# A change to a kernel

A Trainium2 kernel in raw Bass. Each change is traced through the code before it is run; then its result is given, and at the end why.

## The inputs

From the reference program:

~~~python
D_MODEL = 2048
BATCH = 1
SEQ = 256
DEPTH = 1
HEAD_DIM = 128
MIX_WIDTH = D_MODEL
NSA_HEADS = MIX_WIDTH // 2 // HEAD_DIM
NSA_KV_GROUPS = 2
NSA_HPG = NSA_HEADS // NSA_KV_GROUPS
MOBA_HEADS = MIX_WIDTH // 2 // HEAD_DIM
CMP_LEN = 32
CMP_STRIDE = 16
CMP_HIDDEN = HEAD_DIM
SEL_LEN = 64
SEL_TOPK = 16
WINDOW = 512
MOBA_BLOCK = 256
MOBA_TOPK = 3
D_FF = 4 * D_MODEL
ROPE_THETA = 10000.0
EPS = 1e-6
NSA_Q_CHUNK = 64
MOBA_Q_CHUNK = 16
NSA_Q_W = NSA_HEADS * HEAD_DIM
NSA_KV_W = NSA_KV_GROUPS * HEAD_DIM
NSA_GATE_W = 3 * NSA_HEADS
MOBA_W = MOBA_HEADS * HEAD_DIM
IN_WIDTHS = (NSA_Q_W,) + (NSA_KV_W,) * 6 + (NSA_GATE_W, MOBA_W, MOBA_W, MOBA_W)
IN_COLS = sum(IN_WIDTHS)
CHUNK = 64
Q_BLOCK = 128
SB_HEAD_DIM = 128
SB_WIDTH = D_MODEL // 4
SB_HEADS = SB_WIDTH // SB_HEAD_DIM
FOX_HEAD_DIM = 128
FOX_WIDTH = D_MODEL // 4
FOX_HEADS = FOX_WIDTH // FOX_HEAD_DIM
RWKV_HEAD_DIM = 64
RWKV_WIDTH = D_MODEL // 2
RWKV_HEADS = RWKV_WIDTH // RWKV_HEAD_DIM
DECAY_LORA = 64
def setup_inputs(seed=0):
    out = dict(first_inputs(seed))
    for name, value in second_inputs(seed + 1).items():
        if name != "x":
            out[name + "_2"] = value
    return out
def setup_inputs(seed=0):
    import zlib
    import numpy as np
    out = dict(_drawn_inputs(seed))
    spreads = {}
    factors = {'pre_norm_mix': 2.926,
     'cmp_k_pos': 8.0,
     'pre_norm_ffn': 2.689,
     'post_norm_ffn': 2.793,
     'rwkv_a0_2': 2.833,
     'rwkv_k_k_2': 47.485,
     'rwkv_ln_w_2': 2.933,
     'rwkv_ln_b_2': 32.023,
     'cmp_v_pos': 8.0}
    for name, (base, spread) in spreads.items():
        noise = np.random.default_rng([zlib.crc32(name.encode()), seed]).standard_normal(out[name].shape)
        drawn = base * np.exp(spread * noise) if base else spread * noise
        out[name] = __import__('jax').numpy.asarray(drawn.astype(out[name].dtype))
    for name, factor in factors.items():
        out[name] = (out[name] * factor).astype(out[name].dtype)
    return out
~~~

## The kernel

This version passes the check below. Parts that the changes do not touch are left out, as marked.

~~~python
from contextlib import ExitStack
import numpy as np
import concourse.bass as bass
from concourse import mybir
F32 = mybir.dt.float32
F32R = mybir.dt.float32r
ACT = mybir.ActivationFunctionType
ALU = mybir.AluOpType
AX = mybir.AxisListType
P = 128
D = 2048
T = 256
KT = D // P
TT = T // P
DH = 128
D_FF = 4 * D
# ... lines 17 to 20 left out
STEP_K = 4
GC = 512
GT = GC // P
RAW, SPLIT = 4, 2
FRONT = 3
CMP_LEN, CMP_STRIDE = 32, 16
NCMP = (T - CMP_LEN) // CMP_STRIDE + 1
NSA_H, GROUPS = 8, 2
QN, KC, VC, VS, VW, KS, KW, QM, KM, VM = 0, 8, 10, 12, 14, 16, 18, 20, 24, 28
MHALF = 12
PROJ1 = 44
GATES = 3 * NSA_H
# ... lines 33 to 51 left out
        self.at, self.flat, self.columns = {}, flat, columns
        t = lin = g = 0
        for name, groups, spg in layers:
# ... lines 55 to 63 left out
        L = self.at[name]
        return L["groups"] if name in self.flat else max(2, RAW // L["spg"])
    def block(self, name, r, s):
        before = self.columns.get(name, ())
        return r * self.at[name]["spg"] + s + sum(before[:r]) + (min(s, before[r]) if r < len(before) else 0)
def first_consts():
    pos = np.arange(T, dtype=np.float32)
# ... lines 71 to 89 left out
    before = same & (i[:, None] < i[None, :])
# ... lines 91 to 97 left out
def build_program(nc, a):
    layers = [("front", FRONT, 4), ("w_in", PROJ1 // GT - FRONT, 4), ("w_o", 4, 4),
              ("up_0", 8, 4), ("down_0", 4, 8), ("up_1", 8, 4), ("down_1", 4, 8),
              ("w_in2", PROJ2 // GT, 4), ("gates2", 12, 4), ("branch", 4, 4), ("w_out2", 4, 4),
              ("up2_0", 8, 4), ("down2_0", 4, 8), ("up2_1", 8, 4), ("down2_1", 4, 8)]
    WIN_ADA = [(0, 1, 0, 1), (2, 3, 1, 4)] + [(1, 1, 1, 1)] * 6
    WO_ADA = [(0, 0, 0, 0), (1, 1, 1, 1), (1, 1, 1, 1), (2, 1, 1, 0)]
    UP_ADA = (0, 4, 4, 4, 4, 0, 0, 0)
    L = Layers(layers, ("front", "w_in", "w_o", "up_0"), {"up_0": UP_ADA})
    NFRONT, NWIN, NWO = 32, 36, 12
# ... lines 108 to 116 stand in the diff
    w_up2, w_down2 = matrix(a["w_mlp_up_2"]), matrix(a["w_mlp_down_2"])
    weights = {"w_o": (matrix(a["w_o"]), 0, 0), "up_0": (w_up, 0, 0), "up_1": (w_up, 0, D_FF // 2),
               "down_0": (w_down, 0, 0), "down_1": (w_down, HT, 0),
               "w_in2": (matrix(a["w_in_2"]), 0, 0), "gates2": (matrix(a["w_gates_2"]), 0, 0),
               "w_out2": (matrix(a["w_out_2"]), 0, 0), "up2_0": (w_up2, 0, 0), "up2_1": (w_up2, 0, D_FF // 2),
               "down2_0": (w_down2, 0, 0), "down2_1": (w_down2, HT, 0)}
    top = [16512]
    def at(name, shape, dt, offset):
        return nc.alloc_sbuf_tensor_at(name, shape, dt, offset=offset)
# ... lines 126 to 136 left out
    raw = new("raw", [P, RAW, STEP_K, GC])
# ... lines 138 to 155 left out
    R0 = 229368 // 32 * 32 - 84 * 1024
    NC1 = 2 * T + 2 * TT * NCMP
    c1 = at("c1", [P, NC1], F32, B0)
# ... lines 159 to 169 left out
    sqo = at("sqo", [P, TT, GC], F32, R0 + 80 * 1024)
# ... lines 171 to 173 left out
    K1 = 1024
    proj = at("proj", [P, PROJ1, T], F32, R0)
    yf = at("yf", [P, 2, GT, T], F32, R0)
    x_f = at("x_f", [P, KT, T], F32, R0 + 52 * K1)
    std = at("std", [P, T], F32, R0 + 68 * K1)
    gwL = at("gwL", [P, KT, GATES], F32R, R0 + 69 * K1)
    ada_acc, ada_acc2 = at("ada_acc", [P, 2, 2, GC], F32, R0 + 76 * K1), at("ada_acc2", [P, 2, 2, GC], F32, B0)
    adas = [at(f"ada{n}", [P, STEP_K, GC], F32, o_)
            for n, o_ in enumerate((*(R0 + (20 + 8 * n) * K1 for n in range(4)), X0, X0 + 8 * K1))]
    assert B0 + 8 * K1 <= R0
# ... lines 184 to 193 stand in the diff
    pcmp = at("pcmp", [P, TT, 4, NCMP], F32, R0 + 70 * K1)
    gate = at("gate", [P, TT, GATES], F32, R0 + 71 * K1)
    posk = at("posk", [P, 2, CMP_LEN], F32, R0 + 71 * K1 + 256)
    cw2 = at("cw2", [P, 2, P], F32, R0 + 71 * K1 + 512)
    chid = at("chid", [P, 2, GROUPS * NCMP], F32, R0 + 71 * K1 + 1536)
    kcT = at("kcT", [P, GROUPS * NCMP], F32, R0 + 71 * K1 + 1792)
    vc = at("vc", [NCMP, GROUPS, P], F32, R0 + 73 * K1)
# ... lines 201 to 203 left out
    gw = at("gw", [P, KT, GATES], F32, SW0)
# ... lines 205 to 256 left out
    ps = nc.alloc_psum_tensor("ps", [P, 8, 512], F32)
    def flat(ap):
        return ap.rearrange("p a b -> p (a b)")
# ... lines 260 to 269 left out
    with ExitStack() as ctx:
        def sem(name):
            return ctx.enter_context(nc.semaphore(name))
        raw_in = [sem(f"raw_in{s}") for s in range(RAW)]
        wh_ready, wl_ready, step_done = sem("wh_ready"), sem("wl_ready"), sem("step_done")
        ada_in = [sem(f"ada_in{n}") for n in range(6)]
        ada_sum, ada_rows, mod_out = sem("ada_sum"), sem("ada_rows"), sem("mod_out")
        evacuated, coef_ready = sem("evacuated"), sem("coef_ready")
        consts_in, x_in, c1_in = sem("consts_in"), sem("x_in"), sem("c1_in")
        c_in, csig_ready, x_spill, x_tok_in = sem("c_in"), sem("csig_ready"), sem("x_spill"), sem("x_tok_in")
# ... lines 280 to 286 left out
        dve_chain, act_chain, pool_chain = sem("dve_chain"), sem("act_chain"), sem("pool_chain")
        gw_in, gw_hi, gw_lo, gate_done, gate_ready = (sem(n) for n in ("gw_in", "gw_hi", "gw_lo", "gate_done", "gate_ready"))
        swap_in, rope_cos, roped, pos_in = (sem("swap_c_in"), sem("swap_q_in")), sem("rope_cos"), sem("roped"), sem("pos_in")
        vT_done, vtok_ready = sem("vT_done"), sem("vtok_ready")
        cmp_in, xc_ready, cmp_sum, cmp_sig, cmp_hid, cmp_kv, cmp_ready = (
            sem(n) for n in ("cmp_in", "xc_ready", "cmp_sum", "cmp_sig", "cmp_hid", "cmp_kv", "cmp_ready"))
        scores, masked, exped, weight, probs_ready = (
            sem(n) for n in ("scores", "masked", "exped", "weight", "probs_ready"))
        pT_done, pT_ready, pv_done, oH_ready, oL_ready = (
            sem(n) for n in ("pT_done", "pT_ready", "pv_done", "oH_ready", "oL_ready"))
# ... lines 297 to 357 left out
        def lin(name, i, r, s=0):
            l, U = L[name], L.unroll(name)
            return l["l0"] + r * l["spg"] + s + i * (U * l["spg"])
# ... lines 361 to 383 left out
        def column_of(r):
            return GT * r if r < 2 else 20 + 8 * ((r - 2) % 3) + 4 * ((r - 2) // 3)
        rope_units = [(KC, 2, 3), (KS, 4, 5), (0, 4, 6), (4, 4, 7), (QM, 4, 8), (KM, 4, 9), (QM + MHALF, 4, 11), (KM + MHALF, 4, 12)]
# ... lines 387 to 390 left out
        for name in L.order:
            if name.startswith("up"):
                up_groups_before[name] = L[name]["g0"] - seen_up
                seen_up += L[name]["groups"]
        block = ctx.enter_context(nc.Block())
        @block.sync
        def _(sp):
            sp.dma_start(cvec[:, :], a["c"]).then_inc(c_in, 16)
            sp.dma_start(b_ada[:, :, :], a["b_ada"]).then_inc(consts_in, 16)
            sp.dma_start(common[:, :], a["common"]).then_inc(consts_in, 16)
            sp.dma_start(vecs[:, :, :], a["vecs"]).then_inc(consts_in, 16)
            def ada_block(j):
                if ada_before[j] >= 0:
# ... lines 404 to 445 stand in the diff
                    return
                for r in range(L[name]["groups"]):
                    for s in range(L[name]["spg"]):
                        if L.block(name, r, s) == j - RAW:
                            sp.wait_ge(wl_ready, RAW + lin(name, 0, r, s) + 1)
                        elif s < UP_ADA[r] and L.block(name, r, s) + 1 == j - RAW:
                            sp.wait_ge(ada_sum, STEP_K * (up_ada(r, s)[2] + 1))
            def flat_stream(name):
                w, k0, n0 = weights[name]
                for r in range(L[name]["groups"]):
                    for s in range(L[name]["spg"]):
                        j = L.block(name, r, s)
# ... lines 458 to 472 stand in the diff
            def stream(name):
                l, U = L[name], L.unroll(name)
                w, k0, n0 = weights[name]
                def body(i, r):
                    for s in range(l["spg"]):
                        slot, _ = raw_loads(name, i, r, s)
                        sp.wait_ge(wl_ready, lin(name, i, r, s) + 1)
                        sp.dma_start(raw[:, slot, :, :],
# ... lines 481 to 487 stand in the diff
            sp.wait_ge(ada_sum, STEP_K * 6 * KT)
            sp.dma_start(c2[:, :], a["c2"]).then_inc(c2_in, 16)
            sp.dma_start(rwv[:, :], a["rwv"]).then_inc(c2_in, 16)
            stream("w_in2")
            sp.wait_ge(y_ready, 4 * (XB + 1))
            sp.dma_start(a["out"].rearrange("(p r) t -> p (r t)", p=P), x[:, :, :].rearrange("p a f -> p (a f)")).then_inc(x_out, 16)
# ... lines 494 to 505 left out
            def branch_loads(i, r):
                for s, (w, k) in enumerate(((wa, 0), (wb, 0), (wc, 0), (wc, STEP_K))):
                    slot, _ = raw_loads("branch", i, r, s)
                    sp.wait_ge(wl_ready, lin("branch", i, r, s) + 1)
                    sp.dma_start(raw[:, slot, :, :], w[:, k:k + STEP_K, bass.ds(r * GC + i * (2 * GC), GC)]
                                 ).then_inc(raw_in[slot], 16)
# ... lines 512 to 514 left out
            for c in range(KT // GT):
                sp.wait_ge(outT_ready, c + 1)
                sp.dma_start(matrix(a["out"])[:, GT * c:GT * (c + 1), :], out_f[:, GT * c:GT * (c + 1), :]).then_inc(out_sem, 16)
            sp.wait_ge(out_sem, 16 * (KT // GT))
        @block.scalar
        def _(act):
            act.sem_inc(gstd_ready, 1)
            chain = Chain(act, act_chain)
            def split(name, i, r, s):
                slot, count = raw_loads(name, i, r, s)
                act.wait_ge(raw_in[slot], count)
                act.wait_ge(step_done, lin(name, i, r, s) + 1)
                nc.scalar.activation(wH[:, s % SPLIT if L[name]["spg"] > 1 else r % SPLIT, :, :], raw[:, slot, :, :],
                                     ACT.Copy).then_inc(wh_ready, 1)
# ... lines 529 to 546 left out
            def copy_to(dst, func=ACT.Copy):
                def evac(name, i, r):
                    act.wait_ge(step_done, SPLIT + lin(name, i, r, L[name]["spg"] - 1) + 1)
# ... lines 550 to 552 left out
            def square_relu(name, i, r):
                act.wait_ge(step_done, SPLIT + lin(name, i, r, L[name]["spg"] - 1) + 1)
# ... lines 555 to 560 left out
                nc.scalar.activation(flat(hidH[:, bass.ds(GT * r + i * (GT * L.unroll(name)), GT), :]), hid[:, :],
                                     ACT.Copy).then_inc(hidH_ready, 1)
            def out_tokens(name, i, r):
                act.wait_ge(step_done, SPLIT + lin(name, i, r, L[name]["spg"] - 1) + 1)
                nc.scalar.activation(o[:, :, bass.ds(GC * r + i * (GC * L.unroll(name)), GC)], ps[:, acc(name, r):acc(name, r) + 2, :],
                                     ACT.Copy).then_inc(evacuated, 1)
            def token_squares(name, i, r):
                act.wait_ge(step_done, SPLIT + lin(name, i, r, L[name]["spg"] - 1) + 1)
# ... lines 569 to 578 left out
            def take_rows(m, dst):
                act.wait_ge(rows_done, m + 1)
                nc.scalar.activation(dst[:, :], ps[:, 4:8, :].rearrange("p a b -> p (a b)"), ACT.Copy).then_inc(rows_ready, 1)
# ... lines 582 to 602 left out
            act.wait_ge(x_in, 16)
# ... lines 604 to 608 left out
            for n in range(2 * (KT // GT)):
                t, c = n // (KT // GT), n % (KT // GT)
                act.wait_ge(xT_done, n + 1)
                nc.scalar.activation(x[:, t, c * GC:(c + 1) * GC], ps[:, 5 + 2 * (n % 2), :], ACT.Copy).then_inc(xT_out, 1)
            act.wait_ge(gw_in, 16)
            nc.scalar.activation(gwH[:, :, :], gw[:, :, :], ACT.Copy).then_inc(gw_hi, 1)
            def front_split(c, n):
                l = FRONT * c + n
                act.wait_ge(raw_in[l % RAW], 16 * (l // RAW + 1))
                act.wait_ge(step_done, l + 1)
                nc.scalar.activation(wH[:, l % SPLIT, :, :], raw[:, l % RAW, :, :], ACT.Copy).then_inc(wh_ready, 1)
            for c in range(KT // STEP_K):
                front_split(c, 0)
                act.wait_ge(coef_ready, c + 1)
# ... lines 623 to 630 left out
                nc.scalar.activation(flat(actH[:, GT * c:GT * (c + 1), :]), flat(yf[:, c % 2, :, :]), ACT.Copy).then_inc(h_ready, 1)
                front_split(c, 1)
                front_split(c, 2)
            def front_out(n):
                act.wait_ge(step_done, SPLIT + FRONT * (KT // STEP_K - 1) + n + 1)
                if n == 0:
                    nc.scalar.activation(flat(proj[:, KC:KC + GT, :]), bank2(0), ACT.Copy).then_inc(evacuated, 1)
                    return
                k, v = KS + 2 * (n - 1), VS + 2 * (n - 1)
                nc.scalar.activation(flat(proj[:, k:k + 2, :]), ps[:, 2 * n, :], ACT.Copy)
                nc.scalar.activation(flat(proj[:, v:v + 2, :]), ps[:, 2 * n + 1, :], ACT.Copy).then_inc(evacuated, 1)
            def swap_halves(u):
                tile, n, out = rope_units[u]
                dst = swap_c if u == 0 else swap_q
                act.wait_ge(evacuated, out)
                if u >= 2:
                    act.wait_ge(roped, u)
                for lo, hi in ((0, P // 2), (P // 2, 0)):
# ... lines 649 to 657 stand in the diff
                kind = subs[b][0]
                act.wait_ge(masked, b + 1)
                for t in range(TT):
                    for h in range(4):
                        p = pcmp[:, t, h, :] if kind == "cmp" else (probs0, probs1)[t][:, b % 2, h, :]
                        bias = nmx[:, b % 2, t, h:h + 1]
                        if kind == "cmp":
                            ins = nc.scalar.activation(p, p, ACT.Exp, bias=bias, scale=SCALE)
                        else:
                            ins = nc.scalar.activation(p, p, ACT.Exp, bias=bias, scale=SCALE,
                                                       accum_out=rsum[:, b % 2, t, h:h + 1])
                ins.then_inc(exped, 1)
            def take_pT(b):
                if b:
                    act.wait_ge(pv_done, b)
                if subs[b][0] == "cmp":
                    act.wait_ge(pT_done, 3 * b + 3)
                    nc.scalar.activation(flat(pcT[:, :, :]), flat(ps[0:NCMP, 2:4, :]), ACT.Copy).then_inc(pT_ready, 3)
                    return
                for n, (dst, bank) in enumerate(((pT0[:, :, 0:P], 3), (pT0[:, :, P:T], 2), (pT1[:, :, :], 4))):
                    act.wait_ge(pT_done, 3 * b + n + 1)
                    nc.scalar.activation(dst, ps[:, bank, :].rearrange("p (h n) -> p h n", h=4), ACT.Copy).then_inc(pT_ready, 1)
            def out_high(b):
# ... lines 681 to 683 left out
                nc.scalar.activation(flat(dst), bank2(6), ACT.Copy).then_inc(oH_ready, 1)
            front_out(0)
            split("w_in", 0, 0, 0)
            swap_halves(0)
            front_out(1)
            split("w_in", 0, 0, 1)
# ... lines 690 to 694 left out
            split("w_in", 0, 0, 2)
            split("w_in", 0, 0, 3)
            act.wait_ge(xc_ready, 1)
            v_tokens(0, 3)
            v_tokens(1, 2)
            split("w_in", 0, 1, 0)
            w_in_out(0)
# ... lines 702 to 720 stand in the diff
                split("w_in", 0, r, 1)
                split("w_in", 0, r, 2)
                if subs[b][6]:
                    out_high(b)
                exps(b + 1)
                if r == 5:
                    v_tokens(2, 3)
                split("w_in", 0, r, 3)
                if r == 5:
                    v_tokens(3, 3)
            split("w_o", 0, 0, 0)
            exps(7)
            w_in_out(7)
            take_pT(6)
            split("w_o", 0, 0, 1)
# ... lines 736 to 755 left out
            def rwkv_early(i, ahead, part):
# ... lines 757 to 765 left out
                if part == 1:
                    wait(lora_done, 3, 4)
                    nc.scalar.activation(flat(gg[:, :, :]), ps[:, 5, :], ACT.Copy).then_inc(sig_ready, 1)
# ... lines 769 to 778 left out
            def rwkv_turn(i, more):
# ... lines 780 to 782 left out
                nc.scalar.activation(rtok[:, :, :, :].rearrange("p i j d -> p (i j d)"), ps[:, 4, :], ACT.Copy).then_inc(tok_ready, 1)
# ... lines 784 to 793 left out
                for f, m4 in enumerate(HALVES):
                    wait(x1_done, 2, f + 1)
                    nc.scalar.activation(flat(Xm[:, m4, :]), ps[:, f, :], ACT.Copy).then_inc(x1_ready, 1)
                for v in range(1, len(LEVELS)):
                    for f, m4 in enumerate(HALVES):
                        wait(w1_done, 10, 2 * v - 1 + f)
                        nc.scalar.activation(flat(W1[:, m4, :]), ps[:, f, :], ACT.Copy).then_inc(w1_ready, 1)
                for c in range(TT * 2):
                    wait(rhs_done, 4, c + 1)
                    nc.scalar.activation(rhs[:, :], ps[:, 0, 0:RHEADS * RHEAD], ACT.Copy).then_inc(rhs_ready, 1)
# ... lines 804 to 807 left out
                    nc.scalar.activation(uf[rows, :], ps[rows, 1, 0:RHEADS * RHEAD], ACT.Copy).then_inc(u_ready, 1)
# ... lines 809 to 811 left out
                nc.scalar.activation(flat(yb[:, :, :]), ps[:, 6, :], ACT.Copy).then_inc(yb_ready, 1)
# ... lines 813 to 817 left out
                nc.scalar.activation(flat(yH[:, bass.ds(2 * 4 + i * RJ, RJ), :]), flat(yb[:, :, :]), ACT.Copy).then_inc(ycH_ready, 1)
# ... lines 819 to 829 left out
            for n in range(4):
                act.wait_ge(v2T_done, n + 1)
                nc.scalar.activation(vtok2[:, 2 * n:2 * n + 2, :, :].rearrange("p a t d -> p (a t d)"), ps[:, 4 + n % 2, :],
                                     ACT.Copy).then_inc(v2_ready, 1)
# ... lines 834 to 893 left out
        def _(dve):
# ... lines 895 to 897 left out
            def split(name, i, r, s):
                slot, _ = raw_loads(name, i, r, s)
                l = lin(name, i, r, s)
                b = s % SPLIT if L[name]["spg"] > 1 else r % SPLIT
                dve.wait_ge(wh_ready, l + 1)
                dve.wait_ge(step_done, l + 1)
                nc.vector.tensor_tensor(wL[:, b, :, :], raw[:, slot, :, :], wH[:, b, :, :].bitcast(F32),
                                        ALU.subtract).then_inc(wl_ready, 1)
# ... lines 906 to 1006 left out
            def ada_block(j):
                dve.wait_ge(ada_in[ada_slot[j]], ada_count[j])
                total(j, adas[ada_slot[j]])
# ... lines 1010 to 1029 left out
            def front_coefficients(c):
# ... lines 1031 to 1033 left out
                nc.vector.scalar_tensor_tensor(coef[:, 0, part], mod[:, 1, part], 1.0, vecs[:, 0, part], ALU.add, ALU.mult
                                               ).then_inc(coef_ready, 1)
# ... lines 1036 to 1055 left out
            next_block = [NFRONT]
            def ada_blocks(n):
                for _ in range(n):
                    ada_block(next_block[0])
                    next_block[0] += 1
            def rope(u):
                tile, n, _ = rope_units[u]
                half = swap_c if u == 0 else swap_q
                dve.wait_ge(swap_in[u > 0], 32 * max(u, 1))
                if u == 0:
                    dve.wait_ge(c1_in, 16)
# ... lines 1067 to 1069 left out
            def compress_inputs():
                dve.wait_ge(pos_in, 16)
# ... lines 1072 to 1104 left out
            def weights_of(b):
                kind, q, _, _, gk, _, _ = subs[b]
# ... lines 1107 to 1123 left out
            def out_low(b):
# ... lines 1125 to 1128 left out
                nc.vector.tensor_tensor(flat(dst), bank2(6), flat(high).bitcast(F32), ALU.subtract).then_inc(oL_ready, 1)
            split("w_in", 0, 0, 0)
            rope(0)
            split("w_in", 0, 0, 1)
            compress_inputs()
            rope(1)
            ada_blocks(1)
            split("w_in", 0, 0, 2)
            split("w_in", 0, 0, 3)
            ada_blocks(1)
            split("w_in", 0, 1, 0)
            ada_blocks(2)
            rope(2)
            split("w_in", 0, 1, 1)
# ... lines 1143 to 1157 stand in the diff
                b = r - 2
                split("w_in", 0, r, 0)
                ada_blocks(1)
                split("w_in", 0, r, 1)
                if r in rope_in:
                    rope(rope_in[r])
                ada_blocks(1)
                split("w_in", 0, r, 2)
# ... lines 1166 to 1169 left out
                ada_blocks(1)
                weights_of(b + 1)
                split("w_in", 0, r, 3)
                ada_blocks(1)
# ... lines 1174 to 1200 left out
            def up_totals(i, r, s):
                if s < UP_ADA[r]:
                    slot, count, j = up_ada(r, s)
                    dve.wait_ge(raw_in[slot], count)
# ... lines 1205 to 1515 left out
        def _(pe):
# ... lines 1517 to 1525 left out
            def layer_t(name, xH, xL, arrives=None, rows=None):
                spg = L[name]["spg"]
                pe.wait_ge(evacuated, 2 + L[name]["g0"])
                def body(i, r):
                    pe.wait_ge(evacuated, grp(name, i, r) + 1)
                    peeled = isinstance(i, int) and i == 0 and r == 0
                    for s in range(spg):
                        if arrives and peeled:
                            pe.wait_ge(arrives[0], arrives[1] + s + 1)
                        pe.wait_ge(wl_ready, RAW + lin(name, i, r, s) + 1)
                        b = s % SPLIT
                        for k in range(STEP_K):
                            kk = s * STEP_K + k
                            for t in range(TT):
                                ts = slice(t * P, (t + 1) * P)
                                for j, (v, w) in enumerate(((xH, wH), (xH, wL), (xL, wH))):
                                    ins = nc.tensor.matmul(ps[:, acc(name, r) + t, :], v[:, kk, ts], w[:, b, k, :],
                                                           start=(kk == 0 and j == 0), stop=(kk == STEP_K * spg - 1 and j == 2),
                                                           skip_group_check=True)
# ... lines 1545 to 1559 left out
            def layer(name, xH, xL, arrives=None, turn=None):
                spg = L[name]["spg"]
                pe.wait_ge(evacuated, 2 + L[name]["g0"])
                def body(i, r):
                    pe.wait_ge(evacuated, grp(name, i, r) + 1)
                    for s in range(spg):
                        if arrives and isinstance(i, int) and i == 0 and r == 0:
                            pe.wait_ge(arrives[0], arrives[1] + s + 1)
                        pe.wait_ge(wl_ready, RAW + lin(name, i, r, s) + 1)
# ... lines 1569 to 1598 left out
            def ada_total(g, bank, col):
                pe.wait_ge(ada_sum, 4 * STEP_K * (g + 1))
                if g > 8:
                    pe.wait_ge(mod_out, g - 8)
                for n in range(GT):
                    for j in range(2):
                        ins = nc.tensor.matmul(ps[:, bank, col + n:col + n + 1], ada_sums(g)[:, j, n * P:(n + 1) * P],
                                               ones[:, 0:1], start=(n == 0 and j == 0), stop=(j == 1), skip_group_check=True)
                ins.then_inc(ada_rows, 1)
            def gate_part(c):
                for t in range(TT):
                    for k in range(STEP_K * c, STEP_K * (c + 1)):
                        for j, (v, w) in enumerate(((actH, gwH), (actL, gwH), (actH, gwL))):
                            ins = nc.tensor.matmul(ps[:, 7, t * GATES:(t + 1) * GATES], v[:, k, t * P:(t + 1) * P], w[:, k, :],
                                                   start=(t == 0 and k == 0 and j == 0), stop=(k == KT - 1 and j == 2),
# ... lines 1614 to 1624 stand in the diff
                    pe.wait_ge(wl_ready, RAW + l + 1)
                    for k in range(STEP_K):
                        kk = c * STEP_K + k
                        for m in range(GT):
                            out = ps[:, 2 * n + m // 2, (m % 2) * T:(m % 2 + 1) * T]
                            cols = slice(m * P, (m + 1) * P)
                            for j, (w, v) in enumerate(((wH, actH), (wH, actL), (wL, actH))):
                                ins = nc.tensor.matmul(out, w[:, l % SPLIT, k, cols], v[:, kk, :],
# ... lines 1633 to 1638 stand in the diff
            ins.then_inc(gate_done, 1)
            def w_in_step(r, s):
                if s == 0:
                    pe.wait_ge(evacuated, 3 if r == 0 else 2 + FRONT + r)
                pe.wait_ge(wl_ready, RAW + lin("w_in", 0, r, s) + 1)
                for k in range(STEP_K):
                    kk = s * STEP_K + k
                    for n in range(GT):
                        out = ps[:, n // 2, (n % 2) * T:(n % 2 + 1) * T]
                        cols = slice(n * P, (n + 1) * P)
                        for j, (w, v) in enumerate(((wH, actH), (wH, actL), (wL, actH))):
                            ins = nc.tensor.matmul(out, w[:, s % SPLIT, k, cols], v[:, kk, :],
                                                   start=(kk == 0 and j == 0 and n % 2 == 0),
                                                   stop=(kk == KT - 1 and j == 2), skip_group_check=True)
                ins.then_inc(step_done, 1)
            def w_o_step(r, s):
                if s == 0:
                    pe.wait_ge(evacuated, grp("w_o", 0, r) + 1)
                pe.wait_ge(wl_ready, RAW + lin("w_o", 0, r, s) + 1)
                for k in range(STEP_K):
                    kk = s * STEP_K + k
                    for t in range(TT):
                        ts = slice(t * P, (t + 1) * P)
                        for j, (low, w) in enumerate(((False, wH), (False, wL), (True, wH))):
                            ins = nc.tensor.matmul(ps[:, acc("w_o", r) + t, :], ycols(low, kk)[:, ts], w[:, s % SPLIT, k, :],
                                                   start=(kk == 0 and j == 0), stop=(kk == KT - 1 and j == 2),
                                                   skip_group_check=True)
# ... lines 1666 to 1672 left out
            def score(b):
                kind, q, kt, _, _, _, _ = subs[b]
                pe.wait_ge(roped, roped_for[b])
                if b >= 1:
                    pe.wait_ge(masked, b)
                    pe.wait_ge(pT_ready, 3 * (b if b < 7 else 6))
                if kind == "cmp":
                    for t in range(TT):
                        for h in range(4):
                            c = (t * 4 + h) * NCMP
                            ins = nc.tensor.matmul(ps[:, 2, c:c + NCMP], proj[:, q + h, t * P:(t + 1) * P],
                                                   kcT[:, kt * NCMP:(kt + 1) * NCMP], start=(t == 0 and h == 0), stop=True,
                                                   skip_group_check=True)
                else:
                    for h in range(4):
                        nc.tensor.matmul(ps[:, 2, h * P:(h + 1) * P], proj[:, q + h, 0:P], proj[:, kt[h], 0:P],
                                         start=(h == 0), stop=True, skip_group_check=True)
                    for h in range(4):
                        ins = nc.tensor.matmul(ps[:, 4 + h // 2, (h % 2) * T:(h % 2 + 1) * T], proj[:, q + h, P:T],
                                               proj[:, kt[h], :], start=(h % 2 == 0), stop=True, skip_group_check=True)
                ins.then_inc(scores, 1)
# ... lines 1694 to 1708 left out
            def values(b):
                kind, _, g, vs, _, first, last = subs[b]
                if first and out_of[b]:
                    pe.wait_ge(oL_ready, out_of[b])
                pe.wait_ge(pT_ready, 3 * b + 3)
                for h in range(4):
                    out = ps[:, 6 + h // 2, (h % 2) * T:(h % 2 + 1) * T]
                    if kind == "cmp":
                        ins = nc.tensor.matmul(out, vc[:, g, :], pcT[:, h, :], start=False, stop=last, skip_group_check=True)
                    else:
                        nc.tensor.matmul(out, vtok(vs[h])[:, 0, :], pT0[:, h, :], start=(first and h % 2 == 0), stop=False,
                                         skip_group_check=True)
                        ins = nc.tensor.matmul(out[:, P:T], vtok(vs[h])[:, 1, :], pT1[:, h, :], start=False, stop=last,
                                               skip_group_check=True)
                ins.then_inc(pv_done, 1)
            w_in_step(0, 0)
            w_in_step(0, 1)
            pe.wait_ge(evacuated, 5)
            v_turned(0, VS, 3)
# ... lines 1728 to 1746 stand in the diff
                             skip_group_check=True)
            for g in range(GROUPS):
# ... lines 1749 to 1756 stand in the diff
                    pe.wait_ge(vtok_ready, 4)
                pe.wait_ge(mod_out, r)
                transposes(b)
                w_in_step(r, 0)
                if b == 0:
                    pe.wait_ge(cmp_ready, GROUPS)
                values(b)
                score(b + 1)
                ada_total(8 + r, 3, 0)
                w_in_step(r, 1)
# ... lines 1767 to 1769 left out
                w_in_step(r, 2)
# ... lines 1771 to 1778 left out
            pe.wait_ge(evacuated, emptied("w_in"))
# ... lines 1780 to 1788 left out
            pe.wait_ge(oL_ready, 3)
            w_o_step(0, 2)
            pe.wait_ge(oL_ready, 4)
# ... lines 1792 to 1811 left out
            def rwkv_early(i, ahead, part):
# ... lines 1813 to 1816 left out
                for j in range(RJ):
                    c, t = slice(j * P, (j + 1) * P), slice(j * T, (j + 1) * T)
                    if part == 0:
                        ins = nc.tensor.matmul(ps[:, 3, t], lw[0:64, 0, c], proj2[0:64, SPEC, :], start=(j == 0), stop=True,
                                               skip_group_check=True)
                    if part == 1:
                        ins = nc.tensor.matmul(ps[:, 4, t], lw[64:P, 0, c], proj2[64:P, SPEC, :], start=(j == 0), stop=True,
                                               skip_group_check=True)
                    if part == 2:
                        ins = nc.tensor.matmul(ps[:, 5, t], lw[:, 1, c], proj2[:, SPEC + 1, :], start=(j == 0), stop=False,
                                               skip_group_check=True)
                if part == 2:
                    for j in range(RJ):
                        c, t = slice(j * P, (j + 1) * P), slice(j * T, (j + 1) * T)
                        ins = nc.tensor.matmul(ps[:, 5, t], lw[96:P, 2, c], proj2[96:P, SPEC + 2, :], start=False, stop=True,
                                               skip_group_check=True)
# ... lines 1833 to 1838 left out
            def rwkv_turn(i, more):
# ... lines 1840 to 1859 left out
                for n, src in enumerate((BT, KTt)):
# ... lines 1861 to 1863 left out
                    for h, (j, hh) in enumerate(hs):
                        for t in range(TT):
                            ins = nc.tensor.matmul(ps[:, 4 * n + h, t * 2 * P:(t + 1) * 2 * P], src[:, j, t * P:(t + 1) * P],
                                                   AR[hh][:, j, t, :, :].rearrange("p a t -> p (a t)"), start=(t == 0), stop=True,
                                                   skip_group_check=True)
# ... lines 1869 to 1895 left out
                for c in range(TT * 2):
# ... lines 1897 to 1899 left out
                    for h, (j, hh) in enumerate(hs):
                        out = ps[:, 0, h * RHEAD:(h + 1) * RHEAD]
                        nc.tensor.matmul(out, AR[hh][:, j, t, 0, :], ST[:, j, hh * RHEAD:(hh + 1) * RHEAD], start=(h == 0), stop=False,
                                         skip_group_check=True)
# ... lines 1904 to 2075 left out
~~~

## The check

Each version is built for the chip and then run in the instruction-level simulator with its race detector on. The run must end, and the outputs must be finite and agree with the reference within bounds. A version can fail by a data race, a semaphore race, a deadlock, NaN or inf, wrong values, a read of memory that it has not written, or a refusal by the build. The simulator fills memory that was never written with NaN and refuses most reads of bytes that still belong to an earlier tile.

## Change 1, to the kernel above

~~~diff
--- before.py
+++ after.py
@@ -108,9 +108,12 @@
     NBEFORE = NFRONT + NWIN + NWO
     assert sum(map(sum, WIN_ADA)) == NWIN and sum(map(sum, WO_ADA)) == NWO and NBEFORE + sum(UP_ADA) == 96
     ada_chunk = [c + 4 * h for c in range(4) for h in range(2)] + list(range(8, 24))
-    ada_slot = [j % 4 for j in range(NFRONT)] + [4 + j % 2 for j in range(NWIN)] + [j % 2 for j in range(NWO)]
+    ada_slot = ([j % 4 for j in range(NFRONT)] + [4 + j % 2 for j in range(12)] + [(4, 5, 2, 3)[j % 4] for j in range(12)]
+                + [(4, 5, 2)[j % 3] for j in range(6)] + [4 + j % 2 for j in range(6)] + [j % 2 for j in range(NWO)])
     ada_count = [16 * ada_slot[:j + 1].count(ada_slot[j]) for j in range(NBEFORE)]
     ada_before = [max((i for i in range(j) if ada_slot[i] == ada_slot[j]), default=-1) for j in range(NBEFORE)]
+    ada_next = {i: [j for j in range(NFRONT, NBEFORE) if ada_before[j] == i and (j < NFRONT + NWIN) == (i < NFRONT + NWIN)]
+                for i in range(NBEFORE)}
     def matrix(ap):
         return ap.rearrange("(k p) n -> p k n", p=P)
     w_ada, w_in, w_up, w_down = matrix(a["w_ada"]), matrix(a["w_in"]), matrix(a["w_up"]), matrix(a["w_down"])
@@ -184,10 +187,10 @@
     yHa, yLa = at("yHa", [P, 8, T], F32R, R0), at("yLa", [P, 8, T], F32R, R0 + 12 * K1)
     vtokN, vtokM = at("vtokN", [P, 4, TT, P], F32, R0 + 8 * K1), at("vtokM", [P, 8, TT, P], F32, R0 + 44 * K1)
     cw1 = at("cw1", [P, 2, CMP_LEN, P], F32, R0 + 20 * K1)
-    xc = at("xc", [P, 2, CMP_LEN, GROUPS * NCMP], F32, R0 + 52 * K1)
+    xc = at("xc", [P, 2, CMP_LEN, GROUPS * NCMP], F32, R0 + 60 * K1)
     probs0 = at("probs0", [P, 2, 4, P], F32, R0 + 52 * K1)
     probs1 = at("probs1", [P, 2, 4, T], F32, R0 + 56 * K1)
-    swap_c = at("swap_c", [P, 2, T], F32, R0 + 60 * K1)
+    swap_c = at("swap_c", [P, 2, T], F32, R0 + 56 * K1)
     pT0 = at("pT0", [P, 4, T], F32, R0 + 64 * K1)
     pcT = at("pcT", [NCMP, 4, T], F32, R0 + 64 * K1)
     pT1 = at("pT1", [P, 4, P], F32, R0 + 68 * K1)
@@ -404,42 +407,79 @@
                     sp.wait_ge(ada_sum, STEP_K * (ada_before[j] + 1))
                 if j == NFRONT:
                     sp.wait_ge(x_spill, 16)
+                if ada_slot[j] in (2, 3) and ada_slot[j] != ada_slot[j - 4] and j >= NFRONT:
+                    sp.wait_ge(cmp_sum, 1)
                 sp.dma_start(adas[ada_slot[j]][:, :, :], ada_source(j)).then_inc(ada_in[ada_slot[j]], 16)
-            def w_in_block(l, k, tile):
+            def weight_block(l):
                 sp.wait_ge(wl_ready, l + 1)
-                sp.dma_start(raw[:, l % RAW, :, :], w_in[:, k * STEP_K:(k + 1) * STEP_K, tile * P:tile * P + GC]
-                             ).then_inc(raw_in[l % RAW], 16)
+                if l < 12:
+                    k, w, n = l // FRONT, w_in, (KC + GT * (l % FRONT)) * P
+                elif l < L["w_o"]["l0"]:
+                    r, k = (l - 12) // STEP_K, l % STEP_K
+                    w, n = w_in, column_of(r) * P
+                else:
+                    r, k = (l - L["w_o"]["l0"]) // STEP_K, l % STEP_K
+                    w, n = weights["w_o"][0], r * GC
+                sp.dma_start(raw[:, l % RAW, :, :], w[:, k * STEP_K:(k + 1) * STEP_K, n:n + GC]).then_inc(raw_in[l % RAW], 16)
+            for j in range(2):
+                ada_block(j)
+            sp.dma_start(x_f[:, :, :], matrix(a["x"])).then_inc(x_in, 16)
+            for j in range(2, 4):
+                ada_block(j)
+            sp.dma_start(gw[:, :, :], matrix(a["w_gate"])).then_inc(gw_in, 16)
+            sp.dma_start(c1[:, :], a["c1"]).then_inc(c1_in, 16)
             for c in range(KT // STEP_K):
                 for n in range(8):
-                    ada_block(8 * c + n)
-                    if c == 0 and n == 1:
-                        sp.dma_start(x_f[:, :, :], matrix(a["x"])).then_inc(x_in, 16)
-                    if n in (3, 5, 7):
-                        m = (n - 3) // 2
-                        w_in_block(FRONT * c + m, c, KC + GT * m)
-                    if c == 1 and n == 0:
+                    if 8 * c + n + 4 < NFRONT:
+                        ada_block(8 * c + n + 4)
+                    if c == 0 and n in (1, 3, 5, 7):
+                        weight_block(n // 2)
+                    if c and n in (0, 2, 5):
+                        weight_block(FRONT * (c - 1) + n // 2 + RAW)
+                    if c == 1 and n == 1:
                         sp.wait_ge(xT_out, 2 * (KT // GT))
                         sp.dma_start(a["out"].rearrange("(p r) t -> p (r t)", p=P), x[:, :, :].rearrange("p a f -> p (a f)")
                                      ).then_inc(x_spill, 16)
-                if c == 0:
-                    sp.dma_start(gw[:, :, :], matrix(a["w_gate"])).then_inc(gw_in, 16)
-                    sp.dma_start(c1[:, :], a["c1"]).then_inc(c1_in, 16)
-            next_block = [NFRONT]
-            def ada_blocks(n):
-                for _ in range(n):
-                    ada_block(next_block[0])
-                    next_block[0] += 1
+            sp.wait_ge(ada_sum, STEP_K * NFRONT)
+            sp.dma_start(posk[:, :, :], a["pos"]).then_inc(pos_in, 16)
+            weight_block(9 + RAW)
+            sp.dma_start(cw1[:, 0, :, :], a["cmp_k_w1"].rearrange("(l d) h -> d l h", d=P)).then_inc(cmp_in, 16)
+            weight_block(10 + RAW)
+            sp.dma_start(cw1[:, 1, :, :], a["cmp_v_w1"].rearrange("(l d) h -> d l h", d=P)).then_inc(cmp_in, 16)
+            sp.dma_start(cw2[:, 0, :], a["cmp_k_w2"]).then_inc(cmp_in, 16)
+            sp.dma_start(cw2[:, 1, :], a["cmp_v_w2"]).then_inc(cmp_in, 16)
+            weight_block(11 + RAW)
+            ada_block(NFRONT)
+            ada_block(NFRONT + 1)
+            used = NFRONT
             for r in range(L["w_in"]["groups"]):
                 for s in range(STEP_K):
-                    w_in_block(lin("w_in", 0, r, s), s, column_of(r))
-                    if r == 0 and s == 1:
-                        sp.wait_ge(ada_sum, STEP_K * NFRONT)
-                        sp.dma_start(posk[:, :, :], a["pos"]).then_inc(pos_in, 16)
-                        sp.dma_start(cw1[:, 0, :, :], a["cmp_k_w1"].rearrange("(l d) h -> d l h", d=P)).then_inc(cmp_in, 16)
-                        sp.dma_start(cw1[:, 1, :, :], a["cmp_v_w1"].rearrange("(l d) h -> d l h", d=P)).then_inc(cmp_in, 16)
-                        sp.dma_start(cw2[:, 0, :], a["cmp_k_w2"]).then_inc(cmp_in, 16)
-                        sp.dma_start(cw2[:, 1, :], a["cmp_v_w2"]).then_inc(cmp_in, 16)
-                    ada_blocks(WIN_ADA[r][s])
+                    weight_block(lin("w_in", 0, r, s) + RAW)
+                    for j in range(used, used + WIN_ADA[r][s]):
+                        for n in ada_next[j]:
+                            ada_block(n)
+                    used += WIN_ADA[r][s]
+                    if r == 2 and s == 0:
+                        for n in range(NFRONT + 12, NFRONT + 24):
+                            if ada_slot[n] in (2, 3) and ada_before[n] < NFRONT:
+                                ada_block(n)
+            sp.wait_ge(ada_sum, STEP_K * (NFRONT + NWIN))
+            for r in range(L["w_o"]["groups"]):
+                for s in range(STEP_K):
+                    l = lin("w_o", 0, r, s) + RAW
+                    if l < L["up_0"]["l0"]:
+                        weight_block(l)
+                    if r == 0 and s == 0:
+                        sp.dma_start(x[:, :, :].rearrange("p a f -> p (a f)"), a["out"].rearrange("(p r) t -> p (r t)", p=P)
+                                     ).then_inc(x_tok_in, 16)
+                    if r == 0 and s == 2:
+                        sp.wait_ge(oL_ready, 4)
+                        ada_block(used)
+                        ada_block(used + 1)
+                    for j in range(used, used + WO_ADA[r][s]):
+                        for n in ada_next[j]:
+                            ada_block(n)
+                    used += WO_ADA[r][s]
             def ring_free(name, j):
                 if j < RAW or not L.columns.get(name):
                     sp.wait_ge(wl_ready, L[name]["l0"] + j + 1)
@@ -458,15 +498,7 @@
                         ring_free(name, j)
                         sp.dma_start(raw[:, j % RAW, :, :], w[:, k0 + s * STEP_K:k0 + (s + 1) * STEP_K, n0 + r * GC:n0 + (r + 1) * GC]
                                      ).then_inc(raw_in[j % RAW], 16)
-                        if name == "w_o":
-                            if r == 0 and s == 3:
-                                sp.wait_ge(ada_sum, STEP_K * (NFRONT + NWIN))
-                                sp.dma_start(x[:, :, :].rearrange("p a f -> p (a f)"), a["out"].rearrange("(p r) t -> p (r t)", p=P)
-                                             ).then_inc(x_tok_in, 16)
-                            if r == 1 and s == 0:
-                                sp.wait_ge(oL_ready, 4)
-                            ada_blocks(WO_ADA[r][s])
-                        elif s < UP_ADA[r]:
+                        if s < UP_ADA[r]:
                             slot, _, n = up_ada(r, s)
                             ring_free(name, j + 1)
                             sp.dma_start(raw[:, slot, :, :], ada_source(n)).then_inc(raw_in[slot], 16)
@@ -481,7 +513,6 @@
                                      w[:, k0 + s * STEP_K:k0 + (s + 1) * STEP_K, bass.ds(n0 + r * GC + i * (U * GC), GC)]
                                      ).then_inc(raw_in[slot], 16)
                 over_groups(sp, name, 0, body)
-            flat_stream("w_o")
             flat_stream("up_0")
             for name in ("down_0", "up_1", "down_1"):
                 stream(name)
@@ -649,9 +680,13 @@
                     act.dma_start(dst[lo:lo + P // 2, :, :], proj[hi:hi + P // 2, tile:tile + n, :]).then_inc(swap_in[u > 0], 16)
             def w_in_out(r):
                 act.wait_ge(step_done, SPLIT + lin("w_in", 0, r, STEP_K - 1) + 1)
+                if r == 6:
+                    act.wait_ge(ada_sum, STEP_K * (NFRONT + 30))
                 nc.scalar.activation(flat(proj[:, tile_of(r):tile_of(r) + GT, :]), bank2(0), ACT.Copy).then_inc(evacuated, 1)
             def v_tokens(n, bank):
                 act.wait_ge(vT_done, n + 1)
+                if n == 2:
+                    act.wait_ge(ada_sum, STEP_K * (NFRONT + 24))
                 dst = vtokN[:, 2 * n:2 * n + 2, :, :] if n < 2 else vtokM[:, 2 * n - 4:2 * n - 2, :, :]
                 nc.scalar.activation(dst.rearrange("p a t d -> p (a t d)"), ps[:, bank, :], ACT.Copy).then_inc(vtok_ready, 1)
             def exps(b):
@@ -702,19 +737,20 @@
             swap_halves(2)
             split("w_in", 0, 1, 1)
             split("w_in", 0, 1, 2)
+            split("w_in", 0, 1, 3)
+            exps(0)
             act.wait_ge(cmp_sum, 1)
             nc.scalar.activation(flat(chid[:, :, :]), ps[:, 6, 0:2 * GROUPS * NCMP], ACT.Sigmoid).then_inc(cmp_sig, 1)
-            split("w_in", 0, 1, 3)
-            exps(0)
-            act.wait_ge(cmp_kv, 1)
-            nc.scalar.activation(kcT[:, :], ps[:, 7, 0:GROUPS * NCMP], ACT.Copy)
-            for g in range(GROUPS):
-                nc.scalar.activation(vc[:, g, :], ps[0:NCMP, 7, 64 + g * P:64 + (g + 1) * P], ACT.Copy
-                                     ).then_inc(cmp_ready, 1)
             for r in range(2, 8):
                 b = r - 2
                 split("w_in", 0, r, 0)
                 w_in_out(r - 1)
+                if r == 2:
+                    act.wait_ge(cmp_kv, 1)
+                    nc.scalar.activation(kcT[:, :], ps[:, 7, 0:GROUPS * NCMP], ACT.Copy)
+                    for g in range(GROUPS):
+                        nc.scalar.activation(vc[:, g, :], ps[0:NCMP, 7, 64 + g * P:64 + (g + 1) * P], ACT.Copy
+                                             ).then_inc(cmp_ready, 1)
                 if r in rope_in:
                     swap_halves(rope_in[r])
                 take_pT(b)
@@ -1143,15 +1179,15 @@
             ada_blocks(3)
             split("w_in", 0, 1, 2)
             ada_blocks(1)
-            dve.wait_ge(cmp_sig, 1)
-            nc.vector.tensor_tensor(flat(chid[:, :, :]), ps[:, 6, 0:2 * GROUPS * NCMP], flat(chid[:, :, :]), ALU.mult
-                                    ).then_inc(cmp_hid, 1)
             modulation(8, 3)
             split("w_in", 0, 1, 3)
             mask_max(0)
             ada_blocks(2)
             dve.wait_ge(gate_ready, 1)
             weights_of(0)
+            dve.wait_ge(cmp_sig, 1)
+            nc.vector.tensor_tensor(flat(chid[:, :, :]), ps[:, 6, 0:2 * GROUPS * NCMP], flat(chid[:, :, :]), ALU.mult
+                                    ).then_inc(cmp_hid, 1)
             modulation(9, 3)
             ada_blocks(2)
             for r in range(2, 8):
@@ -1614,11 +1650,13 @@
                                                    skip_group_check=True)
                 return ins
             pe.wait_ge(std_ready, 1)
+            def front_total(g):
+                if g % 2 == 0 and g:
+                    pe.wait_ge(coef_ready, g // 2)
+                ada_total(g, 6, GT * (g // 2 + 4 * (g % 2)))
+            front_total(0)
+            front_total(1)
             for c in range(KT // STEP_K):
-                if c:
-                    pe.wait_ge(coef_ready, c)
-                for h in range(2):
-                    ada_total(2 * c + h, 6, GT * (c + 4 * h))
                 pe.wait_ge(act_ready, c + 1)
                 for n in range(FRONT):
                     l = FRONT * c + n
@@ -1633,6 +1671,10 @@
                                                        start=(kk == 0 and j == 0 and m % 2 == 0),
                                                        stop=(kk == KT - 1 and j == 2), skip_group_check=True)
                     ins.then_inc(step_done, 1)
+                    if c < 3 and n == 1:
+                        front_total(2 * c + 2)
+                if c < 3:
+                    front_total(2 * c + 3)
                 if c == 0:
                     pe.wait_ge(gw_lo, 1)
                 ins = gate_part(c)
@@ -1728,19 +1770,25 @@
             v_turned(1, VW, 2)
             w_in_step(0, 2)
             w_in_step(0, 3)
+            def compress(lo, hi):
+                for i in range(lo, hi):
+                    n, l = i // CMP_LEN, i % CMP_LEN
+                    ins = nc.tensor.matmul(ps[:, 6, n * GROUPS * NCMP:(n + 1) * GROUPS * NCMP], cw1[:, n, l, :], xc[:, n, l, :],
+                                           start=(i == 0), stop=(l == CMP_LEN - 1), skip_group_check=True)
+                return ins
             w_in_step(1, 0)
             pe.wait_ge(xc_ready, 1)
             pe.wait_ge(cmp_in, 64)
-            for n in range(2):
-                for l in range(CMP_LEN):
-                    ins = nc.tensor.matmul(ps[:, 6, n * GROUPS * NCMP:(n + 1) * GROUPS * NCMP], cw1[:, n, l, :], xc[:, n, l, :],
-                                           start=(n == 0 and l == 0), stop=(l == CMP_LEN - 1), skip_group_check=True)
-            ins.then_inc(cmp_sum, 1)
+            compress(0, 22)
             w_in_step(1, 1)
             pe.wait_ge(vtok_ready, 2)
+            score(0)
+            compress(22, 43)
             ada_total(8, 3, 0)
-            score(0)
             w_in_step(1, 2)
+            compress(43, 64).then_inc(cmp_sum, 1)
+            ada_total(9, 3, 0)
+            w_in_step(1, 3)
             pe.wait_ge(cmp_hid, 1)
             pe.wait_ge(gate_ready, 1)
             nc.tensor.matmul(ps[:, 7, 0:GROUPS * NCMP], cw2[:, 0, :], chid[:, 0, :], start=True, stop=True,
@@ -1749,8 +1797,6 @@
                 ins = nc.tensor.matmul(ps[0:NCMP, 7, 64 + g * P:64 + (g + 1) * P], chid[:, 1, g * NCMP:(g + 1) * NCMP],
                                        cw2[:, 1, :], start=False, stop=True, skip_group_check=True)
             ins.then_inc(cmp_kv, 1)
-            ada_total(9, 3, 0)
-            w_in_step(1, 3)
             for r in range(2, 8):
                 b = r - 2
                 if r == 6:
~~~

### Trace

1. Hunks in order.
 - `ada_slot`: blocks 44-61 also use slots 2 and 3. `ada_next` is new.
 - `xc` moves to R0+60K, `swap_c` to R0+56K.
 - SP stream: new ada prefetch, `weight_block`, new order; `w_o` weights move into it.
 - `flat_stream` loses its `w_o` part.
 - ACT: `w_in_out(6)` and `v_tokens(2)` get `ada_sum` waits; sigmoid and `kcT`/`vc` copies move later.
 - DVE: the `chid` multiply moves after `weights_of(0)`.
 - PE: front totals move earlier; `compress` is split in three (bank 6); `score(0)`, `ada_total(9)` and `w_in_step(1,3)` move.

2. Slots. Blocks 32-43 use 4,5; 44-55 use 4,5,2,3; 56-61 use 4,5,2; 62-67 use 4,5; 68-79 use 0,1. Does every block get issued once? 32 and 33 are explicit. `ada_next` chains 32→34, 42→44, 44→48, 46→50, 54→58, 58→61, 59→62, 65→67. Blocks 46 and 47 have predecessors 30 and 31, never walked by `used`; the `r == 2 and s == 0` loop issues exactly those two. Blocks 68 and 69 are explicit and 68→70 through 77→79 follow. The phase test stops 28→68. Each slot is served in order, so `ada_count` matches.

3. Memory of slots 2 and 3: R0+36K..44K and 44K..52K. `cw1` covers 20K..52K. Block 46 tests slot[42]=4, so `sp.wait_ge(cmp_sum, 1)` runs; block 47 tests slot[43]=5, likewise. `cmp_sum` is incremented by the last compress matmul, and the Trainium skill's TensorE page states that matmuls complete in program order, so all `cw1` reads are over.

4. Does anything overwrite slots 2 and 3 before their totals? `proj` tile i lies at R0+iK. The rope units suggest groups 2-7 land at 20, 24, 28, 32, 36, 40 (`tile_of` itself is left out). Group 6 would hit slot 2; its last user is block 61, index 29 of the phase, and `w_in_out(6)` waits for NFRONT+30. `vtokM` starts at 44K, on slot 3; its last user is 55, index 23, and `v_tokens(2)` waits for NFRONT+24. Both counts are exact.

5. Can those waits hang? DVE totals 12 blocks before r=2 (1+1+2+3+1+2+2) and four per r. NFRONT+24 is reached at the end of DVE's r=4, needing from ACT only work already issued before ACT reaches r=5. NFRONT+30 falls in r=6, while ACT waits in r=7. Block 55 is issued at SP r=3, block 61 at r=5. Neither closes a cycle.

6. Weights. Front: c=0 gives 0-3, c=1 gives 4,5,6, c=2 gives 7,8,9, c=3 gives 10,11,12; then 13,14,15. The w_in loop gives 16..47, w_o gives 48..59, with 60 excluded by `l < L["up_0"]["l0"]`. l=12 is r=0,k=0; l=44 is w_o r=0,k=0. `wl_ready >= l + 1` with the RAW offset means split l-4 is done, protecting slot l%4.

7. SP against DVE in group 1. Weight 21 waits for split 17, before which DVE needs blocks up to 35; those are issued. After split 17 it needs 36-38: 38 follows weight 21. Block 41 follows weight 22, blocks 42 and 43 follow weight 23 (split 19). At r=2, s=0 block 48 waits for total 44, which is loaded, before 46 and 47 go out; DVE needs 46 only two totals later, and weight 25 needs only split 21. No cycle.

8. Front. Weight 4 now follows ada block 12 rather than 13, weight 5 follows 14 and weight 6 follows 17. The DVE order there is left out. PE waits for total 11 after its second step and 15 after its third; a DVE order doing totals 8-11 and 12-15 around those splits fits. `front_total(2)` waits `coef_ready` 1 before touching bank 6 again. The printed lines show no cycle, though this remains a hidden dependency.

9. `gw` at SW0 and `c1` at B0 are loaded earlier, without a wait. Does an early buffer share them? The placement lines are partly left out; no printed early writer does.

10. New addresses. `xc` is 2·32·30·4=7680 B, R0+60K..67.5K, below `std` at 68K. `swap_c` occupies 56K..58K, clear of it. With compression still running, `score(0)` leads to `probs0[:,0]` at 52K..54K and `probs1[:,0]` at 56K..60K: no overlap with `xc`. `swap_c` was read by DVE's `rope(0)`, and `mask_max(0)` comes much later on that queue, after `rope(2)`'s wait on `swap_in`, which follows ACT's wait for `roped` 2. `probs1[:,1]` at 60K needs score(1), after `cmp_sum`; `pT0` needs transposes(0), also later.

11. Compress in bank 6: i runs 0-21, 22-42, 43-63. Only i=0 starts. i=32 opens other columns whose bits i=0 cleared, so it overwrites. Between parts PE writes banks 0,1 (w_in), 2,4,5 (score) and 3 (total), never bank 6. The Trainium skill's PSUM page makes that enough for the accumulation. Sigmoid waits `cmp_sum`, the DVE multiply waits `cmp_sig`.

12. Group-1 cycle hunt. PE: step(1,1), score(0), total 8 (36 totals; DVE has 40 before modulation(8)), step(1,2), `cmp_sum`, total 9 needing 40 totals and `mod_out` 1, step(1,3), then `cmp_hid`. DVE: modulation(8), split(1,3), `mask_max(0)`, `weights_of(0)`, `cmp_sig`, modulation(9). ACT: split(1,3), exps(0) needing `masked` 1, sigmoid, split(2,0), `w_in_out(1)` needing step(1,3), then `cmp_kv`. Each wait points backwards.

13. `kcT`/`vc` copies precede `take_pT(0)`; PE waits `cmp_ready` before `values(0)` overwrites banks 6 and 7. `gate_ready` still guards bank 7.

14. w_o. `x` reload follows `ada_sum` ≥ 272 and the earlier `x_spill` wait. `oL_ready` 4 is waited for after weight 50, which needs only split 46; blocks 68,69 over `proj` 20K..36K come after it. At r=3 issuing 79 waits for total 77, as the phase order requires.

15. The faults sought all close on printed lines. The riskiest accesses are slots 2 and 3 over `cw1`, `proj` and `vtokM`, closed by `cmp_sum`, NFRONT+24 and NFRONT+30. What remains is the unseen DVE front order and the early `gw`/`c1` loads. The forecast is a pass.

Verdict before the run: it passes the check (chance of passing: 77 in 100).

### Result

The version passed the check. It also gave the right result on a Trainium2 chip.

## Why change 1 passed

A near version failed with a data race:

~~~text
RaceCondition: Single-core race (core 0)
READ(xc_98) without proper synchronization with prior op WRITE(probs1_100) which is DVE instruction #212, but this READ is only synchronized with DVE instructions through #204.
Prior Instruction I-4238 : DVE TensorTensor out=[dt.float32@probs1_100_set:[[2048, 128], [1, 1024]]] in=[dt.float32@ps_set+2048:[[4096, 128], [1, 1024]], dt.float32@common_55_set+256:[[513, 128], [0, 4], [1, 256]]] op=AluOpType.add  update:S[dve_chain]++1
[cut]
~~~

From that version to this one:

~~~diff
--- before.py
+++ after.py
@@ -188,8 +188,8 @@
     vtokN, vtokM = at("vtokN", [P, 4, TT, P], F32, R0 + 8 * K1), at("vtokM", [P, 8, TT, P], F32, R0 + 44 * K1)
     cw1 = at("cw1", [P, 2, CMP_LEN, P], F32, R0 + 20 * K1)
-    xc = at("xc", [P, 2, CMP_LEN, GROUPS * NCMP], F32, R0 + 52 * K1)
+    xc = at("xc", [P, 2, CMP_LEN, GROUPS * NCMP], F32, R0 + 60 * K1)
     probs0 = at("probs0", [P, 2, 4, P], F32, R0 + 52 * K1)
     probs1 = at("probs1", [P, 2, 4, T], F32, R0 + 56 * K1)
-    swap_c = at("swap_c", [P, 2, T], F32, R0 + 60 * K1)
+    swap_c = at("swap_c", [P, 2, T], F32, R0 + 56 * K1)
     pT0 = at("pT0", [P, 4, T], F32, R0 + 64 * K1)
     pcT = at("pcT", [NCMP, 4, T], F32, R0 + 64 * K1)
~~~

The tightest place is the split compression. `score(0)` now runs before `compress(22, 43)` and `compress(43, 64)`. Its scores let DVE's `mask_max(0)` write the block-0 halves of `probs0` (R0+52K to 54K) and `probs1` (R0+56K to 60K) while PE still has `xc` reads to issue. No wait separates the reads of `compress(43, 64)` from the DVE writes. The code keeps them right by address alone: `xc` takes 2·32·30·4 = 7680 B from R0+60K and ends at R0+67.5K. The second half of `probs1` starts at R0+60K, but it needs `score(1)`, which PE issues after the last compress part.

The near version left `xc` at R0+52K, ending at R0+59.5K. At 120 B per slice, `probs1` then covers part of slice 34 and all of 35 to 63, which parts two and three read. Its message names exactly that pair: `READ(xc_98)` against the DVE add that writes 1024 elements of `probs1_100` from the score banks at `ps_set+2048`. The deciding rule, from the code and the message, is that SBUF bytes read on one engine and written on another need either an ordering wait or separate addresses. Moving `xc` gives separate addresses. `swap_c` moves to R0+56K, where `rope(0)` reads it before `mask_max(0)` on the same DVE queue, with `rope(2)`'s wait on `swap_in` between them, which follows ACT's wait for `roped` 2.

The trace in hindsight. The forecast was right. Step 10 decided it: it set the new `xc` range against the `probs0` and `probs1` writes that follow `score(0)`, and noted that the second half of `probs1` needs `score(1)`. Step 4 took the group tiles from the rope units because `tile_of` is left out; step 8 assumed a DVE front order; step 9 rested on left-out placement lines. The simulator pass settles those three for the simulator, and the correct chip result shows no harm from them in that run.

To carry over. When a chain of matmuls is split and another producer's work is let in between its parts, compare the byte ranges of the operands still to be read with every buffer that the admitted work causes other engines to write.
